# Moving the FFN down-projection slab splits of down10, down11 and down20 from Pool to ScalarE and VectorE, with the AdaLN tile schedule rearranged to match

A Trainium2 kernel in raw Bass, reviewed for correctness before it was run.

## The reference

~~~python
import jax, jax.numpy as jnp
from jax import lax
import numpy as np
D_MODEL = 1024
BATCH = 1
SEQ = 128
DEPTH = 1
DEC_BATCH = 1
DEC_SEQ = 512
PAST_LEN = 128
GRID_W = 64
RET_HEADS = 4
RET_DK = 128
RET_DV = 256
RET_CHUNK = 128
HG_HEADS = 8
HG_DK = 128
HG_DV = 128
HG_CHUNK = 32
D_FF = 2816
N_MOD = 9
ROPE_BASE = 10000.0
EPS = 1e-6
RET_QK = RET_HEADS * RET_DK
RET_V = RET_HEADS * RET_DV
HG_KW = HG_HEADS * HG_DK
HG_VW = HG_HEADS * HG_DV
SPLITS = (RET_QK, RET_QK, RET_V, RET_V, HG_KW, HG_KW, HG_KW, HG_VW, HG_VW, D_MODEL, D_MODEL)
IN_WIDTH = sum(SPLITS)
kernel_name = 'hybrid_retention_hgrn2_diffusion_step'
def rms_norm(x, w):
    xf = x.astype(jnp.float32)
    y = xf * lax.rsqrt(jnp.mean(xf * xf, axis=-1, keepdims=True) + EPS)
    return (y * w.astype(jnp.float32)).astype(x.dtype)
def head_rms(x):
    return x * lax.rsqrt(jnp.mean(x * x, axis=-1, keepdims=True) + EPS)
def modulate(x, shift, scale):
    return x * (1.0 + scale) + shift
def swiglu(h, w13, w2):
    a, b = jnp.split(h @ w13, 2, axis=-1)
    return (jax.nn.silu(a) * b) @ w2
def rope_2d(x, n_tokens):
    rows = n_tokens // GRID_W
    r, cl = jnp.meshgrid(jnp.arange(rows), jnp.arange(GRID_W), indexing='ij')
    r = r.reshape(-1).astype(jnp.float32)
    cl = cl.reshape(-1).astype(jnp.float32)
    half = x.shape[-1] // 2
    quarter = half // 2
    inv_freq = ROPE_BASE ** (-jnp.arange(quarter, dtype=jnp.float32) / quarter)
    def rot(xh, pos):
        ang = pos[:, None] * inv_freq[None, :]
        cos = jnp.cos(ang)[None, :, None, :]
        sin = jnp.sin(ang)[None, :, None, :]
        x1, x2 = jnp.split(xh, 2, axis=-1)
        return jnp.concatenate([x1 * cos - x2 * sin, x2 * cos + x1 * sin], axis=-1)
    return jnp.concatenate([rot(x[..., :half], r), rot(x[..., half:], cl)], axis=-1)
def to_chunks(x, chunk):
    b, n = x.shape[:2]
    return x.reshape(b, n // chunk, chunk, *x.shape[2:]).swapaxes(0, 1)
def from_chunks(y):
    n, b, chunk = y.shape[:3]
    return y.swapaxes(0, 1).reshape(b, n * chunk, *y.shape[3:])
def retention_scan(q, k, v, log_g, s0):
    C = RET_CHUNK
    idx = jnp.arange(C, dtype=jnp.float32)
    diff = idx[:, None] - idx[None, :]
    causal = diff >= 0
    dmat = jnp.where(causal[None], jnp.exp(jnp.where(causal, diff, 0.0)[None] * log_g[:, None, None]), 0.0)
    q_dec = jnp.exp((idx + 1.0)[:, None] * log_g[None, :])
    k_dec = jnp.exp((C - 1.0 - idx)[:, None] * log_g[None, :])
    c_dec = jnp.exp(C * log_g)
    def step(s, inp):
        qc, kc, vc = inp
        scores = jnp.einsum('bihd,bjhd->bhij', qc, kc) * dmat[None]
        o = (jnp.einsum('bhij,bjhe->bihe', scores, vc)
             + jnp.einsum('bihd,bhde->bihe', qc * q_dec[None, :, :, None], s))
        s = c_dec[None, :, None, None] * s + jnp.einsum('bjhd,bjhe->bhde', kc * k_dec[None, :, :, None], vc)
        return s, o
    s_fin, o = lax.scan(step, s0, (to_chunks(q, C), to_chunks(k, C), to_chunks(v, C)))
    return from_chunks(o), s_fin
def gla_scan(q, k, v, log_f, s0):
    C = HG_CHUNK
    tri = jnp.tril(jnp.ones((C, C), dtype=bool))[None, :, :, None, None]
    def step(s, inp):
        qc, kc, vc, gc = inp
        b = jnp.cumsum(gc, axis=1)
        diff = b[:, :, None] - b[:, None, :]
        dec = jnp.where(tri, jnp.exp(jnp.where(tri, diff, 0.0)), 0.0)
        a = jnp.einsum('bthk,bshk,btshk->bhts', qc, kc, dec)
        o = jnp.einsum('bhts,bshv->bthv', a, vc) + jnp.einsum('bthk,bhkv->bthv', qc * jnp.exp(b), s)
        b_last = b[:, -1]
        s = (jnp.exp(b_last)[..., None] * s
             + jnp.einsum('bshk,bshv->bhkv', kc * jnp.exp(b_last[:, None] - b), vc))
        return s, o
    s_fin, o = lax.scan(step, s0, (to_chunks(q, C), to_chunks(k, C), to_chunks(v, C), to_chunks(log_f, C)))
    return from_chunks(o), s_fin
def flip(t):
    return jnp.flip(t, axis=1)
def mixer(h, s0_ret, s0_hg, use_rope, lp):
    f32 = jnp.float32
    B, L, _ = h.shape
    proj = h @ lp['w_in']
    cuts = np.cumsum(SPLITS)[:-1].tolist()
    rq, rk, rv, rg, hq, hff, hfb, hi, hog, gr, gh = jnp.split(proj, cuts, axis=-1)
    rq = rq.reshape(B, L, RET_HEADS, RET_DK).astype(f32)
    rk = rk.reshape(B, L, RET_HEADS, RET_DK).astype(f32)
    rv = rv.reshape(B, L, RET_HEADS, RET_DV).astype(f32)
    if use_rope:
        rq = rope_2d(rq, L)
        rk = rope_2d(rk, L)
    rk = rk * (RET_DK ** -0.5)
    log_gam = jax.nn.log_sigmoid(lp['ret_decay'].astype(f32))
    of, sf = retention_scan(rq, rk, rv, log_gam[0], s0_ret[:, 0])
    ob, sb = retention_scan(flip(rq), flip(rk), flip(rv), log_gam[1], s0_ret[:, 1])
    o_ret = head_rms(of + flip(ob)).reshape(B, L, RET_V) * jax.nn.silu(rg.astype(f32))
    y_ret = o_ret.astype(h.dtype) @ lp['w_ret_proj']
    q = jax.nn.silu(hq.reshape(B, L, HG_HEADS, HG_DK).astype(f32)) * (HG_DK ** -0.5)
    iv = hi.reshape(B, L, HG_HEADS, HG_DV).astype(f32)
    lb = lp['lb'].reshape(2, HG_HEADS, HG_DK)
    f_f = lb[0] + (1.0 - lb[0]) * jax.nn.sigmoid(hff.reshape(B, L, HG_HEADS, HG_DK).astype(f32))
    f_b = lb[1] + (1.0 - lb[1]) * jax.nn.sigmoid(hfb.reshape(B, L, HG_HEADS, HG_DK).astype(f32))
    of2, sf2 = gla_scan(q, 1.0 - f_f, iv, jnp.log(f_f), s0_hg[:, 0])
    ob2, sb2 = gla_scan(flip(q), flip(1.0 - f_b), flip(iv), flip(jnp.log(f_b)), s0_hg[:, 1])
    o_hg = head_rms(of2 + flip(ob2)) * lp['hg_norm_w'].astype(f32).reshape(HG_HEADS, HG_DV)
    o_hg = o_hg.reshape(B, L, HG_VW) * jax.nn.silu(hog.astype(f32))
    y_hg = o_hg.astype(h.dtype) @ lp['w_hg_proj']
    merged = jax.nn.sigmoid(gr) * y_ret + jax.nn.sigmoid(gh) * y_hg
    out = merged @ lp['w_o']
    return out, jnp.stack([sf, sb], axis=1), jnp.stack([sf2, sb2], axis=1)
def trunk_layer(x, mod, s0_ret, s0_hg, use_rope, lp):
    sh1, sc1, g1, sh2, sc2, g2, sh3, sc3, g3 = jnp.split(mod, N_MOD, axis=-1)
    nw = lp['norm_w']
    x = x + 0.5 * g1 * swiglu(modulate(rms_norm(x, nw[0]), sh1, sc1), lp['ffn1_w13'], lp['ffn1_w2'])
    mix, s_ret, s_hg = mixer(modulate(rms_norm(x, nw[1]), sh2, sc2), s0_ret, s0_hg, use_rope, lp)
    x = x + g2 * mix
    x = x + 0.5 * g3 * swiglu(modulate(rms_norm(x, nw[2]), sh3, sc3), lp['ffn2_w13'], lp['ffn2_w2'])
    return x, s_ret, s_hg
def setup_inputs(seed: int = 0) -> dict:
    key = jax.random.key(seed)
    ks = jax.random.split(key, 24)
    f32 = jnp.float32
    def nrm(k, shape, scale):
        return jax.random.normal(k, shape, f32) * scale
    ret_base = jnp.asarray(np.log(2.0 ** (5.0 + np.arange(RET_HEADS)) - 1.0), f32)
    return {
        'x_prompt': nrm(ks[0], (BATCH, SEQ, D_MODEL), 1.0),
        'x_sample': nrm(ks[1], (DEC_BATCH, DEC_SEQ, D_MODEL), 1.0),
        'state_ret': nrm(ks[2], (DEC_BATCH, DEPTH, 2, RET_HEADS, RET_DK, RET_DV), 0.5),
        'state_hgrn': nrm(ks[3], (DEC_BATCH, DEPTH, 2, HG_HEADS, HG_DK, HG_DV), 0.5),
        'c': nrm(ks[4], (DEC_BATCH, D_MODEL), 1.0),
        'c_ctx': nrm(ks[5], (D_MODEL,), 1.0),
        'ada_w': nrm(ks[6], (DEPTH, D_MODEL, N_MOD * D_MODEL), 0.5 * D_MODEL ** -0.5),
        'ada_b': nrm(ks[7], (DEPTH, N_MOD * D_MODEL), 0.01),
        'norm_w': 1.0 + nrm(ks[8], (DEPTH, 3, D_MODEL), 0.01),
        'ffn1_w13': nrm(ks[9], (DEPTH, D_MODEL, 2 * D_FF), D_MODEL ** -0.5),
        'ffn1_w2': nrm(ks[10], (DEPTH, D_FF, D_MODEL), D_FF ** -0.5),
        'ffn2_w13': nrm(ks[11], (DEPTH, D_MODEL, 2 * D_FF), D_MODEL ** -0.5),
        'ffn2_w2': nrm(ks[12], (DEPTH, D_FF, D_MODEL), D_FF ** -0.5),
        'w_in': nrm(ks[13], (DEPTH, D_MODEL, IN_WIDTH), D_MODEL ** -0.5),
        'ret_decay': ret_base[None, None, :] + nrm(ks[14], (DEPTH, 2, RET_HEADS), 0.1),
        'hg_lb_logits': nrm(ks[15], (2, DEPTH + 1, HG_KW), 0.1),
        'hg_norm_w': 1.0 + nrm(ks[16], (DEPTH, HG_VW), 0.01),
        'w_ret_proj': nrm(ks[17], (DEPTH, RET_V, D_MODEL), RET_V ** -0.5),
        'w_hg_proj': nrm(ks[18], (DEPTH, HG_VW, D_MODEL), HG_VW ** -0.5),
        'w_o': nrm(ks[19], (DEPTH, D_MODEL, D_MODEL), D_MODEL ** -0.5),
        'final_norm_w': 1.0 + nrm(ks[20], (D_MODEL,), 0.01),
    }
def reference(x_prompt, x_sample, state_ret, state_hgrn, c, c_ctx, ada_w, ada_b, norm_w,
              ffn1_w13, ffn1_w2, ffn2_w13, ffn2_w2, w_in, ret_decay, hg_lb_logits, hg_norm_w,
              w_ret_proj, w_hg_proj, w_o, final_norm_w):
    f32 = jnp.float32
    lb_all = jnp.cumsum(jax.nn.softmax(hg_lb_logits.astype(f32), axis=1), axis=1)
    bp = x_prompt.shape[0]
    zero_ret = jnp.zeros((bp, 2, RET_HEADS, RET_DK, RET_DV), f32)
    zero_hg = jnp.zeros((bp, 2, HG_HEADS, HG_DK, HG_DV), f32)
    xp, xs = x_prompt, x_sample
    new_ret, new_hg = [], []
    for l in range(DEPTH):
        lp = {
            'norm_w': norm_w[l], 'ffn1_w13': ffn1_w13[l], 'ffn1_w2': ffn1_w2[l],
            'ffn2_w13': ffn2_w13[l], 'ffn2_w2': ffn2_w2[l], 'w_in': w_in[l],
            'ret_decay': ret_decay[l], 'lb': lb_all[:, l], 'hg_norm_w': hg_norm_w[l],
            'w_ret_proj': w_ret_proj[l], 'w_hg_proj': w_hg_proj[l], 'w_o': w_o[l],
        }
        mod_ctx = (jax.nn.silu(c_ctx) @ ada_w[l] + ada_b[l])[None, None, :]
        mod_lat = (jax.nn.silu(c) @ ada_w[l] + ada_b[l])[:, None, :]
        xp, s_ret, s_hg = trunk_layer(xp, mod_ctx, zero_ret, zero_hg, False, lp)
        new_ret.append(s_ret)
        new_hg.append(s_hg)
        xs, _, _ = trunk_layer(xs, mod_lat, state_ret[:, l].astype(f32), state_hgrn[:, l].astype(f32), True, lp)
    y_prompt = rms_norm(xp, final_norm_w)
    y_sample = rms_norm(xs, final_norm_w)
    new_state_ret = jnp.stack(new_ret, axis=1).astype(x_prompt.dtype)
    new_state_hgrn = jnp.stack(new_hg, axis=1).astype(x_prompt.dtype)
    return (y_prompt, y_sample, new_state_ret, new_state_hgrn)
_drawn_inputs = setup_inputs
def setup_inputs(seed=0):
    import zlib
    import numpy as np
    out = dict(_drawn_inputs(seed))
    spreads = {}
    factors = {'state_ret': 25.176,
     'state_hgrn': 31.125,
     'norm_w': 5.296,
     'hg_norm_w': 48.202,
     'final_norm_w': 34.274}
    for name, (base, spread) in spreads.items():
        noise = np.random.default_rng([zlib.crc32(name.encode()), seed]).standard_normal(out[name].shape)
        drawn = base * np.exp(spread * noise) if base else spread * noise
        out[name] = __import__('jax').numpy.asarray(drawn.astype(out[name].dtype))
    for name, factor in factors.items():
        out[name] = (out[name] * factor).astype(out[name].dtype)
    return out
~~~

## The kernel before

This version passed the check below.

Parts that the change does not touch are left out, as marked.

~~~python
from contextlib import ExitStack
import numpy as np
import concourse.bass as bass
from concourse import mybir
F32 = mybir.dt.float32
F32R = mybir.dt.float32r
U32 = mybir.dt.uint32
ALU = mybir.AluOpType
ACT = mybir.ActivationFunctionType
P = 128
D_MODEL = 1024
KT = D_MODEL // P
CTX, LAT = 128, 512
T = CTX + LAT
NT = T // P
HT = T // 2
D_FF = 2816
RET_HEADS, RET_DK, RET_DV = 4, 128, 256
HG_HEADS, HG_DK, HG_DV = 8, 128, 128
GRID_W = 64
ROPE_BASE = 10000.0
EPS = 1e-6
N_MOD = 9
LEVELS = 7
TINY = 2.0 ** -62
SH1, SC1, G1, SH2, SC2, G2, SH3, SC3, G3 = range(N_MOD)
FF_CHUNKS = (6, 8, 8)
ADA_SLOTS = 2
HEAD_ADA = 2 * KT
ADA_PLAN = (("up10", 5, 2), ("up11", 3, 2), ("down11", 2, 4),
            ("ret", RET_HEADS - 1, 2), ("gmid", 1, 20), ("up20", 3, 2))
GATE_ADA = ((0, 7), (7, 14), (14, 20))
SLOTS = 3
CREDIT = 4
PHASES = []
for _f in (1, 2):
    if _f == 2:
        PHASES += [("hg", HG_HEADS, (0, 1, 2, 0, 2), (0, 1, 0, 1, 0)),
                   ("ret", RET_HEADS, (0, 1, 2, 0, 1, 2), (0, 1, 0, 1, 0, 1)),
                   ("gpre", 1, (0, 1, 2, 1), (0, 1, 0, 1)),
                   ("gmid", KT // 2 - 1, (0, 1, 2, 1) * 2, (0, 1, 0, 1) * 2),
                   ("gend", 1, (0, 1, 2, 1), (0, 1, 0, 1)),
                   ("wo", KT // 4, (0, 2, 1, 2), (0, 1, 0, 1))]
    for _c, _n in enumerate(FF_CHUNKS):
# ... lines 45 to 49 left out
PAIRS = 8
PAIR_SLOTS = ((0, 1, 2), (1, 0, 2))
PAIR_ORDER = ("P1", "P2", "P6", "P5", "P7", "P3", "P4")
PER_PHASE = 7 * PAIRS
def pair_down(q, late):
    return f"down{q // 2 + 1}{q % 2 + late}"
PAIR_DOWNS = [pair_down(_q, 1) for _q in range(4)]
def pair_at(q, kind, j):
    return PER_PHASE * q + 7 * j + PAIR_ORDER.index(kind)
class Stream:
    def __init__(self):
# ... lines 61 to 70 left out
        for name, (steps, slot, _, base, _, _) in self.phase.items():
            for p in range(len(slot)):
# ... lines 73 to 77 left out
                self.gap[name, p] = min(gaps)
    def index(self, name, p, i):
        _, slot, _, base, _, _ = self.phase[name]
        return base + i * len(slot) + p
# ... lines 82 to 91 left out
ST = Stream()
class Ada:
    def __init__(self):
        self.first, self.each, self.total = {}, {}, 0
        for name, steps, each in ADA_PLAN:
            self.first[name], self.each[name] = self.total, each
            self.total += steps * each
    def tile(self, name, i, at):
        return self.first[name] + self.each[name] * i + at
    def slot(self, name, at):
        return (self.first[name] + at) % ADA_SLOTS
    def loads(self, name, i, at):
        return (self.first[name] + at) // ADA_SLOTS + self.each[name] // ADA_SLOTS * i + 1
    def past(self, name):
        return self.first[name] + self.each[name] * dict((n, k) for n, k, _ in ADA_PLAN)[name]
ADA = Ada()
assert ADA.total + HEAD_ADA == N_MOD * KT
C_NAMES = [("ada_b", 72), ("norm_w", 24), ("final_w", 8), ("hg_w", 8), ("lb", 32), ("decay", 8), ("kpos", 2)]
# ... lines 110 to 131 left out
def build(nc, d):
    ctx = ExitStack()
    with ctx:
        def sb(name, shape, dt=F32, scope=ctx):
            return scope.enter_context(nc.sbuf_tensor(name, shape, dt))
        def sem(name):
            return ctx.enter_context(nc.semaphore(name))
# ... lines 139 to 228 left out
        HG_EARLY = 6
# ... lines 230 to 236 left out
        acc = [ctx.enter_context(nc.psum_tensor(f"acc{g}", [P, 2, 512], F32)) for g in range(2)]
        mix = [ctx.enter_context(nc.psum_tensor(f"mix{g}", [P, 2, 512], F32)) for g in range(2)]
# ... lines 239 to 270 left out
        c12_out, c22_out, gate_out, pair_gated = sem("c12_out"), sem("c22_out"), sem("gate_out"), sem("pair_gated")
        def load_slab(sp, name, p, i):
            slot = ST.phase[name][1][p]
            sp.wait_ge(split_done, ST.slot_clear(name, p, i))
            sp.dma_start(raw[:, slot, :], d["w"][ST.index(name, p, i)]).then_inc(loaded[slot], 16)
        def split_slab(pool, name, p, i):
            slot = ST.phase[name][1][p]
            pool.wait_ge(loaded[slot], 16 * ST.loads(name, p, i))
            pool.wait_ge(slab_done, ST.slot_clear(name, p, i))
            pool.sem_inc(pool_waited, 1)
            pool.tensor_scalar(w_hi[:, slot, :], raw[:, slot, :], 1.0, 1.0, ALU.mult, ALU.mult).then_inc(hi_done, 1)
            pool.wait_ge(hi_done, ST.index(name, p, i) + 1)
            pool.tensor_tensor(w_lo[:, slot, :], raw[:, slot, :], w_hi[:, slot, :].bitcast(F32),
                               ALU.subtract).then_inc(split_done, 1)
        def split_hi_act(act, name, p, i):
            slot = ST.phase[name][1][p]
            act.wait_ge(loaded[slot], 16 * ST.loads(name, p, i))
            act.wait_ge(slab_done, ST.slot_clear(name, p, i))
            act.activation(w_hi[:, slot, :], raw[:, slot, :], ACT.Copy).then_inc(hi_done, 1)
        def split_lo_dve(dve, name, p, i):
            slot = ST.phase[name][1][p]
            dve.wait_ge(hi_done, ST.index(name, p, i) + 1)
            dve.tensor_tensor(w_lo[:, slot, :], raw[:, slot, :], w_hi[:, slot, :].bitcast(F32),
                              ALU.subtract).then_inc(split_done, 1)
        def products(pe, name, p, k, src_hi, src_lo, k_tiles=KT, banks=(0, 1)):
            _, slots, sets, _, _, _ = ST.phase[name]
            s, g = slots[p], sets[p]
            for n, (w, r) in enumerate(((w_hi, src_hi), (w_hi, src_lo), (w_lo, src_hi))):
                tile = r[k] if isinstance(r, list) else r[:, k, :]
                for b in banks:
                    last = pe.matmul(acc[g][:, b, 0:HT], w[:, s, k * P:(k + 1) * P], tile[:, b * HT:(b + 1) * HT],
                                     start=(k == 0 and n == 0), stop=(k == k_tiles - 1 and n == 2))
            if k == k_tiles - 1:
                last.then_inc(half_done if banks == (0,) else slab_done, 1)
        def project(pe, name, p, i, src_hi, src_lo, k_tiles=KT, ks=None, tiles_done=None):
            ks = ks or range(k_tiles)
            if ks[0] == 0:
                pe.wait_ge(split_done, ST.after(name, p, i))
                pe.wait_ge(evacuated[ST.phase[name][2][p]], ST.uses(name, p, i))
            for k in ks:
# ... lines 311 to 313 left out
        def project_scaled(pe, name, n, use):
            z_hi, z_lo = Z_TILES[n]
            for p in range(Z_SLABS[n]):
                s, g = ST.phase[name][1][p], ST.phase[name][2][p]
                pe.wait_ge(split_done, ST.after(name, p, 0))
                pe.wait_ge(evacuated[g], ST.uses(name, p, 0))
                if p == 0:
# ... lines 321 to 335 left out
        def tail_halves(pe, name, n, src_hi, src_lo, k_tiles, use):
            i = KT // 4 - 1
            for p in (2, 3):
                pe.wait_ge(split_done, ST.after(name, p, i))
                pe.wait_ge(evacuated[ST.phase[name][2][p]], ST.uses(name, p, i))
                for k in range(k_tiles):
# ... lines 342 to 361 left out
        def load_ada(sp, name, i, spots):
            for at in spots:
                m, slot = ADA.tile(name, i, at), ADA.slot(name, at)
                sp.wait_ge(ada_read, m + 1)
                sp.dma_start(ada_raw[:, slot, :], d["ada"][KT + m]).then_inc(ada_loaded[slot], 16)
        def ada_bias(dve, first, count, sums):
            out = mod[:].rearrange("p a k e -> p (a k) e")[:, bass.ds(first, count), :]
            bias = small["ada_b"][:, bass.ds(first, count)].unsqueeze(2).to_broadcast([P, count, 2])
# ... lines 370 to 399 left out
        def ada_tiles(dve, name, i, spots, first, last, dump):
            for at in spots:
                m, s = ADA.tile(name, i, at), ADA.slot(name, at)
                if at == first:
                    dve.wait_ge(ada_moved, m + 1)
                else:
                    dve.wait_ge(ada_read, ADA_SLOTS + m)
                dve.wait_ge(ada_loaded[s], 16 * ADA.loads(name, i, at))
                for e in range(2):
                    product = dve.tensor_tensor_reduce(out=dump, in0=ada_raw[:, s, :], in1=c_row[:, e, :],
# ... lines 410 to 415 left out
            if spots[-1] == last:
                count = last + 1 - first
                m = ADA.tile(name, i, first)
# ... lines 419 to 421 left out
        LAST = {1: "down12", 2: "wo", 3: "down22"}
        STEP = KT // 4 - 1
        NORM = {(0, None): 0, (1, None): 1, (2, None): 2, (3, 0): 3, (3, 1): 4}
        TILES = {key: KT * at for key, at in NORM.items()}
        Z_TILES = {1: (h_hi, h_lo), 2: (u_hi, u_lo)}
        Z_SLABS = {1: 4, 2: 4}
        Z_NEXT = {1: "hg", 2: "up20"}
# ... lines 429 to 743 left out
        def head_pe(pe):
# ... lines 745 to 756 left out
            for p in range(2):
                pe.wait_ge(split_done, ST.after("up10", p, 0))
                pe.wait_ge(evacuated[ST.phase["up10"][2][p]], ST.uses("up10", p, 0))
            for k in range(KT):
                pe.wait_ge(hlo_done, k + 1)
                for p in range(2):
                    products(pe, "up10", p, k, h_hi, h_lo)
        def up_act(act, f, c):
            name = f"up{f}{c}"
            act.preload_act_table_set("silu_and_others")
            with act.Fori(1 if name == "up20" else 0, FF_CHUNKS[c] // 2) as i:
                for half in range(2):
# ... lines 769 to 772 left out
                    acc_read(act, name, pb, i)
                    act.activation(u_hi[:, j, 0:T], u_full[:], ACT.Copy).then_inc(uhi_done, 1)
        def up_dve(dve, f, c, base):
            name = f"up{f}{c}"
# ... lines 777 to 793 left out
        HALF_K = KT // 2
        HALF_W = HALF_K * P
        S_AT = {"P5": 0, "P6": 1, "P7": 2, "P3": 3}
# ... lines 797 to 819 left out
        def pair_load(sp, q, j):
            if j >= 2:
                sp.wait_ge(pair_lo, pair_at(q, "P4", j - 2) + 1)
            elif q % 2:
                sp.wait_ge(pair_lo, PER_PHASE * q)
            else:
                sp.wait_ge(t_summed, 4 * HALF_K * (q // 2 + 1))
            sp.dma_start(pair_raw[:, j % 2, :], d["wp"][PAIRS * q + j]).then_inc(pair_loaded[j % 2], 16)
        def load_gate_ada(sp, i, n):
            lo, hi = GATE_ADA[i]
            if lo + n < hi:
                load_ada(sp, "gmid", 0, (lo + n,))
        def load_pairs(sp, q, then=None):
            for j in range(PAIRS):
                pair_load(sp, q, j)
                if j == 1 and then:
                    then()
                if q == 0 and 0 < j < 7:
                    load_ada(sp, "up11", (j - 1) // 2, ((j - 1) % 2,))
        def pair_ready(eng, q, j):
            eng.wait_ge(pair_loaded[j % 2], 16 * (PAIRS // 2 * q + j // 2 + 1))
        def pair_sum_pool(pool, q, j, kind):
            n = 4 * (PAIRS * q + j) + S_AT[kind]
            pair_ready(pool, q, j)
            if n >= 4:
                qq, jj = (q, j - 1) if j else (q - 1, PAIRS - 1)
                pool.wait_ge(pair_lo, pair_at(qq, kind, jj) + 1)
            if kind == "P6":
                pool.wait_ge(pair_summed, n)
            if kind == "P3":
                pool.wait_ge(pair_summed, n - 1)
# ... lines 851 to 855 left out
        def pair_hi_act(act, q, j, kind):
            n = pair_at(q, kind, j) - PER_PHASE * q
            if kind in S_AT:
                act.wait_ge(pair_summed, 4 * (PAIRS * q + j) + S_AT[kind] + 1)
            else:
                pair_ready(act, q, j)
            if n < 6:
                act.wait_ge(slab_done, ST.after(pair_down(q, 0), (0, 2, 3)[n // 2], STEP))
            else:
                act.wait_ge(pair_done, PER_PHASE * q + n - 5)
            slot, lo = pair_half(q, kind, j)
            act.activation(w_hi[:, slot, lo:lo + HALF_W], pair_weight(j, kind), ACT.Copy).then_inc(pair_hi, 1)
        def pair_lo_dve(dve, q, j, kind):
            dve.wait_ge(pair_hi, pair_at(q, kind, j) + 1)
            if kind in S_AT:
                dve.wait_ge(pair_summed, 4 * (PAIRS * q + j) + S_AT[kind] + 1)
            slot, lo = pair_half(q, kind, j)
            dve.tensor_tensor(w_lo[:, slot, lo:lo + HALF_W], pair_weight(j, kind),
                              w_hi[:, slot, lo:lo + HALF_W].bitcast(F32), ALU.subtract).then_inc(pair_lo, 1)
        def pair_product(pe, q, j, kind):
            slot, lo = pair_half(q, kind, j)
# ... lines 877 to 879 left out
            for k in range(HALF_K):
                cols = slice(lo + k * P, lo + (k + 1) * P)
                for n, (w, t) in enumerate(((w_hi, hi), (w_hi, low), (w_lo, hi))):
                    last = pe.matmul(bank, w[:, slot, cols], t[:, k, :], start=(k == 0 and n == 0),
                                     stop=(k == HALF_K - 1 and n == 2))
            last.then_inc(pair_done, 1)
        def pair_pe(pe, q):
            down = pair_down(q, 1)
            for j in range(PAIRS):
# ... lines 889 to 892 left out
                if j == 0:
                    pe.wait_ge(evacuated[0], ST.uses(down, 0, 0))
                if m:
                    pe.wait_ge(c11_out, m)
                pair_product(pe, q, j, "P2")
                if q % 2 == 0 and j == 0:
                    pe.wait_ge(t_lo_done, HALF_K * (q // 2 + 1))
                pair_product(pe, q, j, "P6")
                if j == 0:
                    pe.wait_ge(evacuated[1], ST.uses(down, 1, 0))
                if m:
                    pe.wait_ge(c22_out, m)
                pair_product(pe, q, j, "P5")
                pair_product(pe, q, j, "P7")
                pair_product(pe, q, j, "P3")
                pair_product(pe, q, j, "P4")
        def pair_base(q):
            return u_base(q // 2 + 1, q % 2 + 1)
        def pair_quarters(j):
            return pair_out[j % 2].rearrange("p (a b) n -> p a b n", b=2)
        def both(ap):
            return ap.unsqueeze(1).to_broadcast([P, 2, HT])
        DUMPED = {(0, j): ADA.first["up11"] + j - 1 for j in range(2, PAIRS)}
        DUMPED[1, 0] = ADA.past("down11")
        def pair_c11_dve(dve, q, j):
            dve.wait_ge(pair_done, pair_at(q, "P6", j) + 1)
            dve.wait_ge(p1_out, PAIRS * q + j + 1)
            dve.wait_ge(ulo_done, pair_base(q) + j)
            if (q, j) in DUMPED:
                dve.wait_ge(ada_read, ADA_SLOTS + DUMPED[q, j])
            dve.tensor_tensor(pair_quarters(j)[:, :, 0, :], both(pair_p1), acc_v[0], ALU.add).then_inc(c11_out, 1)
        def pair_u3_dve(dve, q, j):
            dve.wait_ge(pair_done, pair_at(q, "P7", j) + 1)
            dve.wait_ge(c11_out, PAIRS * q + j + 1)
            dve.tensor_tensor(pair_quarters(j)[:, :, 1, :], both(pair_out[j % 2][:, 2, :]), acc_v[1], ALU.add).then_inc(u3_out, 1)
        def pair_c12_dve(dve, q, j):
            m = PAIRS * q + j
            dve.wait_ge(pair_done, pair_at(q, "P4", j) + 1)
            dve.wait_ge(u3_out, m + 1)
            dve.tensor_tensor(pair_out[j % 2][:, 1:3, :], pair_quarters(j)[:, :, 1, :], mix_v[0], ALU.add).then_inc(c12_out, 1)
            dve.wait_ge(c12_out, m + 1)
            last = pair_out[j % 2][:, 3, :]
            dve.tensor_tensor(last, last, acc[1][:, 0, 0:HT], ALU.add).then_inc(c22_out, 1)
        def pair_linear(j):
            return pair_out[j % 2][:, 0:2, :]
        def pair_gate(j):
            return pair_out[j % 2][:, 2:4, :]
        def pair_gated_dve(dve, q, j):
            dve.wait_ge(gate_out, PAIRS * q + j + 1)
            dve.tensor_tensor(pair_linear(j), pair_linear(j), pair_gate(j), ALU.mult).then_inc(pair_gated, 1)
        def pair_ulo_dve(dve, q, j):
# ... lines 944 to 946 left out
        def pair_p1_act(act, q, j):
            m = PAIRS * q + j
            act.wait_ge(pair_done, pair_at(q, "P1", j) + 1)
            if m:
                act.wait_ge(c11_out, m)
            act.activation(pair_p1, mix[1][:, j % 2, 0:HT], ACT.Copy).then_inc(p1_out, 1)
        def pair_gate_act(act, q, j):
            act.wait_ge(c22_out, PAIRS * q + j + 1)
            act.activation(pair_gate(j), pair_gate(j), ACT.Silu).then_inc(gate_out, 1)
        def pair_uhi_act(act, q, j):
            act.wait_ge(pair_gated, PAIRS * q + j + 1)
            act.activation(halves(u_hi[:, j, 0:T]), pair_linear(j), ACT.Copy).then_inc(uhi_done, 1)
        def pair_act(act, q):
            act.preload_act_table_set("silu_and_others")
# ... lines 961 to 977 left out
            pair_uhi_act(act, q, PAIRS - 1)
        def pair_begin_dve(dve, q):
            pair_lo_dve(dve, q, 0, "P1")
            pair_lo_dve(dve, q, 0, "P2")
            pair_lo_dve(dve, q, 0, "P6")
        def pair_dve(dve, q):
            pair_lo_dve(dve, q, 0, "P5")
            pair_lo_dve(dve, q, 0, "P7")
            for j in range(PAIRS):
                more = j + 1 < PAIRS
                pair_lo_dve(dve, q, j, "P3")
                if j:
                    pair_c12_dve(dve, q, j - 1)
                pair_lo_dve(dve, q, j, "P4")
                if more:
                    pair_lo_dve(dve, q, j + 1, "P1")
                if j:
                    pair_gated_dve(dve, q, j - 1)
                pair_c11_dve(dve, q, j)
                if more:
                    pair_lo_dve(dve, q, j + 1, "P2")
                if j:
                    pair_ulo_dve(dve, q, j - 1)
                if q == 0 and 0 < j < 7:
                    dve.wait_ge(ulo_done, pair_base(q) + j + 1)
                    ada_tiles(dve, "up11", (j - 1) // 2, ((j - 1) % 2,), 0, 1, pair_dump[(j - 1) % 2])
                if more:
                    pair_lo_dve(dve, q, j + 1, "P6")
                pair_u3_dve(dve, q, j)
                if more:
                    pair_lo_dve(dve, q, j + 1, "P5")
                    pair_lo_dve(dve, q, j + 1, "P7")
            pair_c12_dve(dve, q, PAIRS - 1)
            pair_gated_dve(dve, q, PAIRS - 1)
            pair_ulo_dve(dve, q, PAIRS - 1)
        def token_sums_dve(dve, f, k):
            dve.wait_ge(h_full, KT * (f - 1) + HALF_K + k + 1)
            k_at = HALF_K * (f - 1) + k
            if k_at:
                dve.wait_ge(t_lo_done, k_at)
            b11, b12 = x_norm[:, k, 0:HT], x_norm[:, k, HT:T]
            b21, b22 = x_norm[:, HALF_K + k, 0:HT], x_norm[:, HALF_K + k, HT:T]
            dve.tensor_tensor(t_sum[:, 0, :], b12, b11, ALU.subtract).then_inc(t_summed, 1)
            dve.tensor_tensor(t_sum[:, 2, :], b22, b12, ALU.subtract).then_inc(t_summed, 1)
            dve.wait_ge(t_summed, 4 * k_at + 1)
            dve.tensor_tensor(t_sum[:, 1, :], b22, t_sum[:, 0, :], ALU.subtract).then_inc(t_summed, 1)
            dve.wait_ge(t_summed, 4 * k_at + 3)
            dve.tensor_tensor(t_sum[:, 3, :], b21, t_sum[:, 1, :], ALU.subtract).then_inc(t_summed, 1)
        def token_lo_dve(dve, f, k):
            k_at = HALF_K * (f - 1) + k
            dve.wait_ge(t_hi_done, k_at + 1)
            dve.wait_ge(t_summed, 4 * k_at + 4)
            dve.tensor_tensor(t_lo[:, :, k, :], t_sum[:, 0:3, :], t_hi[:, :, k, :].bitcast(F32), ALU.subtract)
            dve.tensor_tensor(h_lo[:, k, HT:T], t_sum[:, 3, :], h_hi[:, k, HT:T].bitcast(F32), ALU.subtract).then_inc(t_lo_done, 1)
        def token_sums_act(act, f):
            act.wait_ge(hlo_done, TILES[2 * f - 2, None] + KT)
            for k in range(HALF_K):
                for tile in (k, HALF_K + k):
                    for lo, hi, e in segments(None):
                        last = act.activation(x_norm[:, tile, lo:hi], x_norm[:, tile, lo:hi], ACT.Identity,
                                              bias=mod[:, 6 * f - 6, tile, e:e + 1])
                    last.then_inc(h_full, 1)
            for k in range(HALF_K):
                act.wait_ge(t_summed, 4 * (HALF_K * (f - 1) + k) + 4)
                act.activation(t_hi[:, :, k, :], t_sum[:, 0:3, :], ACT.Copy)
                act.activation(h_hi[:, k, HT:T], t_sum[:, 3, :], ACT.Copy).then_inc(t_hi_done, 1)
        def down_dve(dve, f, c):
            name, part = f"down{f}{c}", G1 if f == 1 else G3
            pieces = small_chain(dve) if (f, c) == (1, 1) else iter(())
            for i in range(KT // 4):
                for p in range(4):
                    residual_tile(dve, name, i, p, part)
                    for _ in range((3, 2, 2, 1)[p]):
                        next(pieces, None)
                    k = 4 * i + p
                    if c == 0 and 0 < k <= HALF_K:
                        token_lo_dve(dve, f, k - 1)
                    if c == 0 and k < HALF_K:
                        token_sums_dve(dve, f, k)
                    if (f, c, i, p) == (1, 1, 0, 0):
                        dve.wait_ge(ulo_done, u_base(f, c + 1) + 1)
                    if (f, c) == (1, 1):
                        ada_tiles(dve, name, i, (p,), 0, 3, pair_dump[0])
                    if (i, p) == (STEP, 2):
                        pair_begin_dve(dve, 2 * (f - 1) + c)
        def ff_pe(pe, f, c, base, use):
            name = f"up{f}{c}"
            if c == 0:
                if f == 2:
                    project_scaled(pe, name, 2, Uses.norm3[1])
                    for p in range(4):
                        project(pe, name, p, 1, h_hi, h_lo, tiles_done=None if p else (hlo_done, TILES[2, None]))
                else:
                    project(pe, name, 2, 0, h_hi, h_lo)
                    project(pe, name, 3, 0, h_hi, h_lo)
            q = 2 * (f - 1) + c - 1
            if c:
# ... lines 1075 to 1080 left out
            for i in range(KT // 4):
                for p in range(2 if (f, c, i) == (2, 2, STEP) else 4):
                    if c and i == 0 and p < 2:
                        pe.wait_ge((c11_out, c22_out)[p], PAIRS * (q + 1))
                    project(pe, name, p, i, u_hi, u_lo, FF_CHUNKS[c],
                            tiles_done=(ulo_done, base + 1) if i == p == 0 else None)
# ... lines 1087 to 1090 left out
        def make_scale(dve, n):
            dve.wait_ge(ada_moved, 1 + ADA.past("down11" if n == 1 else "gmid"))
            sc = mod[:, 3 * n + 1, :, :]
            nw = small["norm_w"][:, KT * n:KT * (n + 1)].unsqueeze(2).to_broadcast([P, KT, 2])
            dve.scalar_tensor_tensor(out=sc, in0=sc, scalar=1.0, in1=nw, op0=ALU.add, op1=ALU.mult).then_inc(coef_done, 1)
        def make_gate(dve, n):
            dve.wait_ge(ada_moved, 1 + (KT, ADA.past("gmid"), ADA.total)[n])
            g = mod[:, 3 * n + 2, :, :]
            dve.tensor_scalar(g, g, 1.0 if n == 1 else 0.5, None, ALU.mult).then_inc(coef_done, 1)
# ... lines 1100 to 1130 left out
            step(dve.tensor_tensor(log_u, log_u, is_zero, ALU.add))
            step(dve.scalar_tensor_tensor(out=log_gam[:], in0=z, scalar=0.0, in1=log_u, op0=ALU.min, op1=ALU.subtract))
            yield
            step(dve.tensor_tensor(total, e0, e1, ALU.add))
            step(dve.reciprocal(total, total))
            step(dve.tensor_tensor(lb[:].rearrange("p (w k) -> p w k", w=2), e0, total, ALU.mult))
            step(dve.tensor_scalar(lb_rest[:], lb[:], -1.0, 1.0, ALU.mult, ALU.add))
        def small_chain_act(act):
            act.wait_ge(small_done, 4)
            act.activation(soft[:, 1, :], soft[:, 1, :], ACT.Exp)
            act.activation(soft[:, 2, :], soft[:, 2, :], ACT.Exp)
            act.activation(gam_tmp[:, 0, :], gam_tmp[:, 0, :], ACT.Exp, scale=-1.0).then_inc(small_act, 1)
            act.wait_ge(small_done, 5)
            act.activation(gam_tmp[:, 2, :], gam_tmp[:, 1, :], ACT.Ln).then_inc(small_act, 1)
            act.wait_ge(small_done, 14)
            for w in range(2):
                cols = slice(RET_HEADS * w, RET_HEADS * (w + 1))
                act.activation(k_decay[:, cols], log_gam[:, cols], ACT.Exp, scale=small["kpos"][:, w:w + 1])
            act.activation(c_decay[:], log_gam[:], ACT.Exp, scale=float(P))
        F_, B_, Q_, O_, V_ = range(5)
        hg_sig, hg_gate, hg_key, hg_query, hg_og = (sem("hg_" + n) for n in ("sig", "gate", "key", "query", "og"))
        hg_ln, hg_scan, hg_arg, hg_exp, hg_qk = (sem("hg_" + n) for n in ("ln", "scan", "arg", "exp", "qk"))
        hg_lev, hg_ktok, hg_kv, hg_state = (sem("hg_" + n) for n in ("lev", "ktok", "kv", "state"))
        hg_o, hg_osq, hg_ss, hg_rstd, hg_out = (sem("hg_" + n) for n in ("o", "osq", "ss", "rstd", "out"))
        hg_vt, hg_sin_ld, hg_dec, hg_fin = (sem("hg_" + n) for n in ("vt", "sin", "dec", "fin"))
        hg_keyed = sem("hg_keyed")
        N_ARG = LEVELS + 2
        N_QK = LEVELS + 3
# ... lines 1159 to 1162 left out
        def hg_evac(act, h, p):
# ... lines 1164 to 1173 left out
            g = ST.phase["hg"][2][p]
            act.activation(halves(pre[:, p, :]), acc_v[g], ACT.Copy).then_inc(evacuated[g], 1)
        def hg_start_act(act, h, squares=None, evac=None):
            again = not (isinstance(h, int) and h == 0)
# ... lines 1178 to 1205 left out
        def hg_act(act, m, h, next_evac, slabs):
# ... lines 1207 to 1209 left out
            act.wait_ge(hg_vt, m + 1)
            act.activation(v_tok[:].rearrange("p c t -> p (c t)"), mix_r[0][:, 0:T], ACT.Copy).then_inc(mixed[0], 1)
            for u in range(LEVELS):
                act.wait_ge(hg_arg, N_ARG * m + u + 1)
# ... lines 1214 to 1230 left out
            for n in range(2):
                act.wait_ge(hg_ktok, 2 * m + n + 1)
                act.activation(k_tok[:, n].rearrange("p c t -> p (c t)"), mix_r[n][:, 0:4 * P],
                               ACT.Copy).then_inc(mixed[n], 1)
            for slab in slabs[3:]:
                split_hi_act(act, *slab)
# ... lines 1237 to 1285 left out
        def split_hg(pool):
            for p in range(2):
                split_slab(pool, "hg", p, 0)
            pool.wait_ge(hi_done, ST.index("hg", 1, 1))
            pool.wait_ge(split_done, ST.index("hg", 1, 1) + CREDIT)
            split_slab(pool, "hg", 1, 1)
        def hg_slabs(h):
            return [("hg", p, h) for p in range(2, 5)] + [("hg", p, h + 1) for p in range(2)]
        RET_SLABS = [("ret", p, 0) for p in range(2, 6)]
# ... lines 1295 to 1401 left out
        HG_TILES = ((0, 1, 2, 3), (0, 2, 3, 4))
# ... lines 1403 to 1580 left out
        def ret_turn_dve(dve, m):
# ... lines 1582 to 1585 left out
            for w, (p, dst) in enumerate(((K_, 0), (Q2_, 1))):
# ... lines 1587 to 1589 left out
                dve.tensor_tensor(r_tmp[:, w, :], r_swap[:, w, :], sin[:], ALU.mult).then_inc(rt_tmp, 1)
                dve.wait_ge(rt_tmp, w + 1 if first else RET_HEADS + 2 * m + w + 1)
                dve.tensor_tensor(r_rot[:, dst, :], r_rot[:, dst, :], r_tmp[:, w, :], ALU.add).then_inc(rt_kq, 1)
        def ret_dve(dve, m, last):
# ... lines 1594 to 1714 left out
        def _(sp):
# ... lines 1716 to 1736 left out
            sp.dma_start(ident[:], d["ident"]).then_inc(in_tab, 16)
            load_slab(sp, "up10", 3, 0)
            load_ada(sp, "up10", 0, (0, 1))
            for i in range(1, FF_CHUNKS[0] // 2):
                for p in range(4):
                    load_slab(sp, "up10", p, i)
                    if p % 2:
                        load_ada(sp, "up10", 2 * i - 1 + p // 2, (0, 1))
            for i in range(KT // 4):
                for p in range(4):
                    load_slab(sp, "down10", p, i)
            load_pairs(sp, 0)
            for i in range(KT // 4):
                for p in range(4):
                    load_slab(sp, "down11", p, i)
                    if 4 * i + p >= 2:
                        n = 4 * i + p - 2
                        load_ada(sp, "down11", n // 4, (n % 4,))
            load_pairs(sp, 1, lambda: load_ada(sp, "down11", 1, (2, 3)))
            for i in range(KT // 4):
                for p in range(4):
                    load_slab(sp, "down12", p, i)
            with sp.Fori(0, HG_HEADS) as i:
                for p in range(5):
                    load_slab(sp, "hg", p, i)
            for p in range(6):
                load_slab(sp, "ret", p, 0)
            with sp.Fori(1, RET_HEADS) as i:
                for p in range(6):
                    load_slab(sp, "ret", p, i)
                    if p in (2, 3):
# ... lines 1768 to 1803 left out
        def _(pool):
            pool.sem_inc(split_done, CREDIT)
            for name, steps, slots, _ in PHASES:
                if name == "hg":
                    split_hg(pool)
                    pool.wait_ge(hi_done, ST.index("ret", 0, 1))
                    pool.wait_ge(split_done, ST.index("ret", 0, 1) + CREDIT)
                elif name == "up10":
                    pool.wait_ge(hi_done, ST.index(name, 3, 0))
                    pool.wait_ge(split_done, ST.index(name, 3, 0) + CREDIT)
                    split_slab(pool, name, 3, 0)
                    with pool.Fori(1, steps) as i:
                        for p in range(len(slots)):
                            split_slab(pool, name, p, i)
                elif name == "up20":
                    for p in range(2):
                        split_slab(pool, name, p, 0)
                    pool.wait_ge(hi_done, ST.index(name, 1, 1))
                    pool.wait_ge(split_done, ST.index(name, 1, 1) + CREDIT)
                    for p in range(1, 4):
                        split_slab(pool, name, p, 1)
                    with pool.Fori(2, steps) as i:
                        for p in range(len(slots)):
                            split_slab(pool, name, p, i)
                elif name in PAIR_DOWNS:
                    q = PAIR_DOWNS.index(name)
                    for j in range(PAIRS):
                        for kind in ("P5", "P6", "P7", "P3"):
                            pair_sum_pool(pool, q, j, kind)
                    for p in range(4):
                        if p < 3:
                            pool.wait_ge(pair_done, PER_PHASE * (q + 1) - 4 + 2 * p)
                        split_slab(pool, name, p, 0)
                    with pool.Fori(1, steps) as i:
                        for p in range(len(slots)):
                            split_slab(pool, name, p, i)
                else:
                    with pool.Fori(1 if name == "ret" else 0, steps) as i:
                        for p in range(len(slots)):
                            split_slab(pool, name, p, i)
        @block.tensor
        def _(pe):
            pe.sem_inc(slab_done, CREDIT)
            pe.sem_inc(evacuated[0], 1)
            pe.sem_inc(evacuated[1], 1)
            pe.sem_inc(mixed[0], 1)
            pe.sem_inc(mixed[1], 1)
            pe.wait_ge(ones_set, 1)
# ... lines 1852 to 1910 left out
        def _(act):
            act.sem_inc(states_out, 16)
            act.dma_start(c_row[:].rearrange("p e k -> p (e k)"), d["in_c"].to_broadcast([P, 2 * D_MODEL])).then_inc(in_crow, 16)
            for n, w in C_NAMES[:2]:
                act.dma_start(small[n][:], d["in_" + n]).then_inc(in_small, 16)
            act.wait_ge(in_c, 16)
            act.activation(c_col[:], c_col[:], ACT.Silu).then_inc(silu_col_done, 1)
            act.wait_ge(in_crow, 16)
            act.activation(c_row[:], c_row[:], ACT.Silu).then_inc(silu_done, 1)
            head_act(act)
            up_act(act, 1, 0)
            token_sums_act(act, 1)
            pair_act(act, 0)
            small_chain_act(act)
            pair_act(act, 1)
            act.wait_ge(coef_done, 2)
            norm2_act(act)
            act.preload_act_table_set("sigmoid_and_others")
            act.wait_ge(hlo_done, TILES[1, None] + KT)
            act.dma_start(masks[:].rearrange("p u t -> p (u t)"), d["masks"]).then_inc(masks_in, 16)
            hg_start_act(act, 0)
            act.wait_ge(hi_done, ST.index("hg", 2, 1))
            with act.Fori(1, HG_HEADS) as h:
                hg_act(act, h - 1, h, lambda p: hg_evac(act, h, p), hg_slabs(h))
            hg_act(act, HG_HEADS - 1, None, lambda p: ret_evac(act, 0, p), RET_SLABS)
            ret_rope_load(act)
# ... lines 1937 to 1946 left out
            for k in range(HG_EARLY, KT):
                act.activation(hg_hi[k], o_hg[:, k, :], ACT.Copy).then_inc(part_hi, 1)
            for k in range(KT):
                act.activation(ret_hi_tiles[k], o_ret[:, k, :], ACT.Copy).then_inc(part_hi, 1)
            with act.Fori(1, KT // 2) as n:
                for odd in range(2):
                    for p in range(2):
                        gate_evac(act, p, n, odd)
            for k in range(KT):
                act.wait_ge(merge_done, k + 2)
                act.activation(h_hi[:, k, 0:T], merged_tile(k), ACT.Copy).then_inc(part_hi, 1)
            act.wait_ge(coef_done, 4)
            norm3_act(act)
# ... lines 1960 to 1965 left out
        def _(dve):
# ... lines 1967 to 1987 left out
            dve.wait_ge(masks_in, 16)
            dve.wait_ge(split_done, ST.index("hg", 2, 1) + CREDIT)
            with dve.Fori(1, HG_HEADS) as h:
                hg_dve(dve, h - 1, h, hg_slabs(h))
# ... lines 1992 to 2038 left out
def kernel(**inputs):
# ... lines 2040 to 2088 left out
    for n, v in arrays.items():
        d[n] = nc.dram_tensor(n + "_dram", v.shape, mybir.dt.from_np(v.dtype), kind="ExternalInput").ap()
    for n, shape in outs.items():
        d[n] = nc.dram_tensor(n + "_dram", shape, F32, kind="ExternalOutput").ap()
# ... lines 2093 to 2100 left out
~~~

## The change

The change takes most of the high/low weight splitting for `down10`, `down20` and `down11` off the Pool engine. Pool keeps the first two slabs of each phase, ScalarE makes the high halves of the other six, and VectorE makes the low halves between residual tiles. In the six-tile down phases ScalarE and VectorE split only the 768 columns they use. Token sums, the small decay/softmax chain and the AdaLN tiles are spread differently over the steps, so that VectorE and ScalarE can feed the tensor engine and Pool can start the pair sums earlier.

~~~diff
--- before.py
+++ after.py
@@ -26,10 +26,11 @@
 SH1, SC1, G1, SH2, SC2, G2, SH3, SC3, G3 = range(N_MOD)
 FF_CHUNKS = (6, 8, 8)
 ADA_SLOTS = 2
 HEAD_ADA = 2 * KT
-ADA_PLAN = (("up10", 5, 2), ("up11", 3, 2), ("down11", 2, 4),
+ADA_PLAN = (("up10", 5, 2), ("up11", 1, 2), ("down11", 1, 12),
             ("ret", RET_HEADS - 1, 2), ("gmid", 1, 20), ("up20", 3, 2))
+DOWN_ADA = (0, 1, 3, 4, 6, 8, 10, 11, 12)
 GATE_ADA = ((0, 7), (7, 14), (14, 20))
 SLOTS = 3
 CREDIT = 4
 PHASES = []
@@ -285,13 +286,15 @@
         def split_hi_act(act, name, p, i):
             slot = ST.phase[name][1][p]
             act.wait_ge(loaded[slot], 16 * ST.loads(name, p, i))
             act.wait_ge(slab_done, ST.slot_clear(name, p, i))
-            act.activation(w_hi[:, slot, :], raw[:, slot, :], ACT.Copy).then_inc(hi_done, 1)
+            wide = slice(0, FF_CHUNKS[0] * P if name in ("down10", "down20") else KT * P)
+            act.activation(w_hi[:, slot, wide], raw[:, slot, wide], ACT.Copy).then_inc(hi_done, 1)
         def split_lo_dve(dve, name, p, i):
             slot = ST.phase[name][1][p]
             dve.wait_ge(hi_done, ST.index(name, p, i) + 1)
-            dve.tensor_tensor(w_lo[:, slot, :], raw[:, slot, :], w_hi[:, slot, :].bitcast(F32),
+            wide = slice(0, FF_CHUNKS[0] * P if name in ("down10", "down20") else KT * P)
+            dve.tensor_tensor(w_lo[:, slot, wide], raw[:, slot, wide], w_hi[:, slot, wide].bitcast(F32),
                               ALU.subtract).then_inc(split_done, 1)
         def products(pe, name, p, k, src_hi, src_lo, k_tiles=KT, banks=(0, 1)):
             _, slots, sets, _, _, _ = ST.phase[name]
             s, g = slots[p], sets[p]
@@ -833,10 +836,10 @@
             for j in range(PAIRS):
                 pair_load(sp, q, j)
                 if j == 1 and then:
                     then()
-                if q == 0 and 0 < j < 7:
-                    load_ada(sp, "up11", (j - 1) // 2, ((j - 1) % 2,))
+                if q == 0 and j == 1:
+                    load_ada(sp, "up11", 0, (0, 1))
         def pair_ready(eng, q, j):
             eng.wait_ge(pair_loaded[j % 2], 16 * (PAIRS // 2 * q + j // 2 + 1))
         def pair_sum_pool(pool, q, j, kind):
             n = 4 * (PAIRS * q + j) + S_AT[kind]
@@ -911,10 +914,9 @@
         def pair_quarters(j):
             return pair_out[j % 2].rearrange("p (a b) n -> p a b n", b=2)
         def both(ap):
             return ap.unsqueeze(1).to_broadcast([P, 2, HT])
-        DUMPED = {(0, j): ADA.first["up11"] + j - 1 for j in range(2, PAIRS)}
-        DUMPED[1, 0] = ADA.past("down11")
+        DUMPED = {(0, 4): ADA.first["up11"] + 1, (0, 6): ADA.past("up11"), (1, 0): ADA.past("down11")}
         def pair_c11_dve(dve, q, j):
             dve.wait_ge(pair_done, pair_at(q, "P6", j) + 1)
             dve.wait_ge(p1_out, PAIRS * q + j + 1)
             dve.wait_ge(ulo_done, pair_base(q) + j)
@@ -997,11 +999,11 @@
                 if more:
                     pair_lo_dve(dve, q, j + 1, "P2")
                 if j:
                     pair_ulo_dve(dve, q, j - 1)
-                if q == 0 and 0 < j < 7:
+                if q == 0 and j in (3, 5):
                     dve.wait_ge(ulo_done, pair_base(q) + j + 1)
-                    ada_tiles(dve, "up11", (j - 1) // 2, ((j - 1) % 2,), 0, 1, pair_dump[(j - 1) % 2])
+                    ada_tiles(dve, "up11", 0, (j // 2 - 1,), 0, 1, pair_dump[(j - 1) % 2])
                 if more:
                     pair_lo_dve(dve, q, j + 1, "P6")
                 pair_u3_dve(dve, q, j)
                 if more:
@@ -1036,31 +1038,47 @@
                     for lo, hi, e in segments(None):
                         last = act.activation(x_norm[:, tile, lo:hi], x_norm[:, tile, lo:hi], ACT.Identity,
                                               bias=mod[:, 6 * f - 6, tile, e:e + 1])
                     last.then_inc(h_full, 1)
-            for k in range(HALF_K):
-                act.wait_ge(t_summed, 4 * (HALF_K * (f - 1) + k) + 4)
-                act.activation(t_hi[:, :, k, :], t_sum[:, 0:3, :], ACT.Copy)
-                act.activation(h_hi[:, k, HT:T], t_sum[:, 3, :], ACT.Copy).then_inc(t_hi_done, 1)
+            name = f"down{f}0"
+            act.wait_ge(hi_done, ST.index(name, 2, 0))
+            for n in range(KT - 2):
+                split_hi_act(act, name, (n + 2) % 4, (n + 2) // 4)
+                if n in TOKEN_SUMS:
+                    k = TOKEN_SUMS.index(n)
+                    act.wait_ge(t_summed, 4 * (HALF_K * (f - 1) + k) + 4)
+                    act.activation(t_hi[:, :, k, :], t_sum[:, 0:3, :], ACT.Copy)
+                    act.activation(h_hi[:, k, HT:T], t_sum[:, 3, :], ACT.Copy).then_inc(t_hi_done, 1)
+        def down11_act(act):
+            act.wait_ge(hi_done, ST.index("down11", 2, 0))
+            act.wait_ge(pair_done, PER_PHASE)
+            chain = small_chain_act(act)
+            for n in range(KT - 2):
+                split_hi_act(act, "down11", (n + 2) % 4, (n + 2) // 4)
+                if n in (0, 1, 3):
+                    next(chain, None)
+        TOKEN_SUMS, TOKEN_LOWS = (0, 1, 3, 4), (1, 2, 4, 5)
         def down_dve(dve, f, c):
             name, part = f"down{f}{c}", G1 if f == 1 else G3
             pieces = small_chain(dve) if (f, c) == (1, 1) else iter(())
-            for i in range(KT // 4):
-                for p in range(4):
-                    residual_tile(dve, name, i, p, part)
-                    for _ in range((3, 2, 2, 1)[p]):
-                        next(pieces, None)
-                    k = 4 * i + p
-                    if c == 0 and 0 < k <= HALF_K:
-                        token_lo_dve(dve, f, k - 1)
-                    if c == 0 and k < HALF_K:
-                        token_sums_dve(dve, f, k)
-                    if (f, c, i, p) == (1, 1, 0, 0):
+            for n in range(KT):
+                i, p = n // 4, n % 4
+                residual_tile(dve, name, i, p, part)
+                if (f, c) != (2, 1) and n < KT - 2:
+                    split_lo_dve(dve, name, (n + 2) % 4, (n + 2) // 4)
+                for _ in range((3, 2, 2, 1)[p]):
+                    next(pieces, None)
+                if c == 0 and n in TOKEN_LOWS:
+                    token_lo_dve(dve, f, TOKEN_LOWS.index(n))
+                if c == 0 and n in TOKEN_SUMS:
+                    token_sums_dve(dve, f, TOKEN_SUMS.index(n))
+                if (f, c) == (1, 1):
+                    if n == 0:
                         dve.wait_ge(ulo_done, u_base(f, c + 1) + 1)
-                    if (f, c) == (1, 1):
-                        ada_tiles(dve, name, i, (p,), 0, 3, pair_dump[0])
-                    if (i, p) == (STEP, 2):
-                        pair_begin_dve(dve, 2 * (f - 1) + c)
+                    for at in range(DOWN_ADA[n], DOWN_ADA[n + 1]):
+                        ada_tiles(dve, name, 0, (at,), at - at % 4, at - at % 4 + 3, pair_dump[0])
+                if n == 6:
+                    pair_begin_dve(dve, 2 * (f - 1) + c)
         def ff_pe(pe, f, c, base, use):
             name = f"up{f}{c}"
             if c == 0:
                 if f == 2:
@@ -1139,10 +1157,12 @@
             act.wait_ge(small_done, 4)
             act.activation(soft[:, 1, :], soft[:, 1, :], ACT.Exp)
             act.activation(soft[:, 2, :], soft[:, 2, :], ACT.Exp)
             act.activation(gam_tmp[:, 0, :], gam_tmp[:, 0, :], ACT.Exp, scale=-1.0).then_inc(small_act, 1)
+            yield
             act.wait_ge(small_done, 5)
             act.activation(gam_tmp[:, 2, :], gam_tmp[:, 1, :], ACT.Ln).then_inc(small_act, 1)
+            yield
             act.wait_ge(small_done, 14)
             for w in range(2):
                 cols = slice(RET_HEADS * w, RET_HEADS * (w + 1))
                 act.activation(k_decay[:, cols], log_gam[:, cols], ACT.Exp, scale=small["kpos"][:, w:w + 1])
@@ -1745,15 +1765,12 @@
             for i in range(KT // 4):
                 for p in range(4):
                     load_slab(sp, "down10", p, i)
             load_pairs(sp, 0)
-            for i in range(KT // 4):
-                for p in range(4):
-                    load_slab(sp, "down11", p, i)
-                    if 4 * i + p >= 2:
-                        n = 4 * i + p - 2
-                        load_ada(sp, "down11", n // 4, (n % 4,))
-            load_pairs(sp, 1, lambda: load_ada(sp, "down11", 1, (2, 3)))
+            for n in range(KT):
+                load_slab(sp, "down11", n % 4, n // 4)
+                load_ada(sp, "down11", 0, {2: (0, 1), 4: (2,), 5: (3, 4), 6: (5,), 7: (6, 7)}.get(n, ()))
+            load_pairs(sp, 1, lambda: load_ada(sp, "down11", 0, range(8, 12)))
             for i in range(KT // 4):
                 for p in range(4):
                     load_slab(sp, "down12", p, i)
             with sp.Fori(0, HG_HEADS) as i:
@@ -1824,20 +1841,26 @@
                         split_slab(pool, name, p, 1)
                     with pool.Fori(2, steps) as i:
                         for p in range(len(slots)):
                             split_slab(pool, name, p, i)
+                elif name in ("down10", "down20"):
+                    for p in range(2):
+                        split_slab(pool, name, p, 0)
                 elif name in PAIR_DOWNS:
                     q = PAIR_DOWNS.index(name)
                     for j in range(PAIRS):
                         for kind in ("P5", "P6", "P7", "P3"):
                             pair_sum_pool(pool, q, j, kind)
-                    for p in range(4):
+                    pool.wait_ge(hi_done, ST.index(name, 0, 0))
+                    pool.wait_ge(split_done, ST.index(name, 0, 0) + CREDIT)
+                    for p in range(2 if name == "down11" else 4):
                         if p < 3:
                             pool.wait_ge(pair_done, PER_PHASE * (q + 1) - 4 + 2 * p)
                         split_slab(pool, name, p, 0)
-                    with pool.Fori(1, steps) as i:
-                        for p in range(len(slots)):
-                            split_slab(pool, name, p, i)
+                    if name != "down11":
+                        with pool.Fori(1, steps) as i:
+                            for p in range(len(slots)):
+                                split_slab(pool, name, p, i)
                 else:
                     with pool.Fori(1 if name == "ret" else 0, steps) as i:
                         for p in range(len(slots)):
                             split_slab(pool, name, p, i)
@@ -1920,9 +1943,9 @@
             head_act(act)
             up_act(act, 1, 0)
             token_sums_act(act, 1)
             pair_act(act, 0)
-            small_chain_act(act)
+            down11_act(act)
             pair_act(act, 1)
             act.wait_ge(coef_done, 2)
             norm2_act(act)
             act.preload_act_table_set("sigmoid_and_others")
~~~

## The check

The check is the build for the chip, then a run in the instruction-level simulator with its race detector on. The run must end, and the outputs must be finite and agree with the reference within bounds. The ways it can end:

A. it passes
B. a data race: two accesses to the same memory (SBUF, PSUM or DRAM) that nothing orders, a PSUM bank conflict among them
C. a semaphore race: a wait that different increments can meet, or an increment or clear that is not ordered with a wait and can change what the wait sees
D. deadlock or hang: instructions wait on each other for ever, whether the build finds the cycle, the simulator stops, or the run times out
E. NaN or inf turns up in an output or on the way
F. wrong values: finite, but they differ from the reference by more than the check allows
G. a read of memory that was never written or still holds another tile's data, or an access out of bounds
H. the build refuses the kernel: no space, an operand or instruction that the hardware rules do not allow, or a check of the builder such as low-precision accumulation
I. the chip stops the program with an error

## The review, before the run

**Least trusted place: `split_done` passing from Pool to VectorE.** Let b be the index of slab 0 of `down10`. Handover waits elsewhere use `ST.index(...) + CREDIT`, so with all earlier slabs split, `split_done` is b+4. Pool's low split of slab 0 makes it b+5. The tensor engine's wait for slab 1 is then b+6, and Pool's low split of slab 1 should supply that count.

VectorE now also increments this semaphore. At n=0 it runs `residual_tile` for slab 0, then `split_lo_dve` for slab 2. What orders that increment after Pool's slab-1 increment?
- `residual_tile` appears to wait only for slab 0's product. `project` waits per slab, so slab 0 finishing says nothing about slab 1's split.
- `split_lo_dve` waits `hi_done` ≥ index+1. ScalarE supplied that after `act.wait_ge(hi_done, ST.index(name, 2, 0))`, which needs only Pool's slab-1 **high** copy. Pool issues the slab-1 subtract after that copy.
- The raw load and slot-clear waits for slab 2 concern its own slot. `PAIR_SLOTS` and `(0, 2, 3)[n // 2]` imply `down10` slots (0,2,1,2), so slabs 1 and 2 do not share one. Slab 3 reuses slab 1's slot and is ordered; slab 2 is not.

So b+6 can be met either by Pool's slab 1 or by VectorE's slab 2. In the second case the tensor engine may read `w_lo` of slab 1 too early, and the slab-3 load may overwrite `raw` while Pool still reads it. `down11` and `down20` have the same hole.

In simulated time Pool probably wins, because VectorE first waits for a whole slab of matmuls. That is timing, not ordering. The margin is not structural: by the Trainium skill's GPSIMD Engine Reference, a two-input elementwise op there takes about twice VectorE's time.

The older handover has `dve.wait_ge(split_done, ST.index("hg", 2, 1) + CREDIT)`. Here ScalarE and Pool received handover waits, but `down_dve` shows none.

**`hi_done`: safe.** ScalarE waits for Pool's two high copies. Pool waits for both `hi_done` and `split_done` at the next phase's base before splitting again.

**Deadlock in `down10`/`down20`: none found.** ScalarE's copy of slab n+2 needs at most slab n finished, and VectorE has already passed that product. Token sums at n=0,1,3,4 and lows at n=1,2,4,5 alternate, so `t_sum` is rewritten only after the preceding low.

**AdaLN counts: safe.** 10+2+12+6+20+6 = 56, plus 16 is 72. `down11` starts at 12 and ends at 24 as before. `DOWN_ADA` processes 1,2,1,2,2,2,1,1 tiles. A load needs the tile two earlier: tile 2 needs tile 0 (n=0), tile 5 needs tile 3 (n=2), tiles 8 and 9 need 6 and 7 (n=4), tiles 10 and 11 need 8 and 9 (n=5). Each is finished before VectorE waits for that load. Groups of four keep `first` and `last` consistent.

**Dump reuse: safe.** j=3 and j=5 both write `pair_dump[0]`. `DUMPED` makes c11 at j=4 wait for `ada_read` 13 and at j=6 for 14; phase 1 waits for 26.

**Small chain: probably safe.** ScalarE blocks on `small_done` 4, 5 and 14 after high copies 2, 3 and 5. VectorE must reach 4 within three pieces, 5 within five and 14 within eight. The (3,2,2,1) schedule gives eight pieces, and log_gam sits before the last yield, which fits. The hidden pieces leave a small deadlock risk.

**Narrow split: safe.** Six tiles read exactly 768 columns, and the pair halves rewrite their own columns.

**Earlier pair sums: probably safe.** `pair_ready` carries `t_summed`, and later sums wait on `pair_lo`.

**Numerics, shapes, PSUM:** arithmetic and banks are unchanged.

Chances: A 24, B 6, C 61, D 5, E 0, F 1, G 1, H 1, I 1.

Forecast: C.

## The result

The version failed with a semaphore race.

~~~text
SemaphoreRace: DVE (I-13870) increments semaphore 104:split_done from 18 to 19 and is not ordered after SP (I-128)'s wait for it >= 18, which can be met by Pool (I-815) (incremented it to 18) and also by this update: on hardware the wait may pass after either.
~~~

## The repair

A later version passed the same check. Against the failing version:

~~~diff
--- before.py
+++ after.py
@@ -1057,18 +1057,20 @@
                 if n in (0, 1, 3):
                     next(chain, None)
         TOKEN_SUMS, TOKEN_LOWS = (0, 1, 3, 4), (1, 2, 4, 5)
         def down_dve(dve, f, c):
             name, part = f"down{f}{c}", G1 if f == 1 else G3
             pieces = small_chain(dve) if (f, c) == (1, 1) else iter(())
             for n in range(KT):
                 i, p = n // 4, n % 4
                 residual_tile(dve, name, i, p, part)
+                if n == 0 and (f, c) != (2, 1):
+                    dve.wait_ge(split_done, ST.index(name, 2, 0) + CREDIT)
                 if (f, c) != (2, 1) and n < KT - 2:
                     split_lo_dve(dve, name, (n + 2) % 4, (n + 2) // 4)
                 for _ in range((3, 2, 2, 1)[p]):
                     next(pieces, None)
                 if c == 0 and n in TOKEN_LOWS:
                     token_lo_dve(dve, f, TOKEN_LOWS.index(n))
                 if c == 0 and n in TOKEN_SUMS:
                     token_sums_dve(dve, f, TOKEN_SUMS.index(n))
                 if (f, c) == (1, 1):
~~~

## Why

**The fault.** The change gives `split_done` a second incrementing engine inside each of three phases. Pool still splits slabs 0 and 1 (`for p in range(2): split_slab(pool, name, p, 0)`). VectorE now splits the other six through `split_lo_dve(dve, name, (n + 2) % 4, (n + 2) // 4)`, which ends in `.then_inc(split_done, 1)`. Nothing makes VectorE's first increment wait for Pool's last one.

**The numbers.** The semaphore starts at CREDIT = 4. The phase `up10` has `FF_CHUNKS[0] // 2` = 3 steps of four slabs, which is 12 slabs. If `up10` is the first phase, `down10` starts at index 12, and `split_done` is 16 when `up10` is fully split. Pool's slab 0 makes it 17 and slab 1 makes it 18. VectorE's slab 2 makes it 19. These are the values in the message: Pool "incremented it to 18" and DVE goes "from 18 to 19".

The wait that was hit belongs to SP. In the code printed, SP waits on this semaphore only through `sp.wait_ge(split_done, ST.slot_clear(name, p, i))` in `load_slab`. The body of `slot_clear` and the slots of the down phases are left out. A count of 18 fits the load of slab 3 into the slot that slab 1 used, since slab 1 is index 13 and 13 + 1 + 4 = 18.

**Why another order is possible.** Before its first increment of the phase, VectorE has done `residual_tile` for slab 0 and waited for `hi_done` of slab 2. The body of `residual_tile` is left out, but it appears to need only slab 0's product. ScalarE gave that `hi_done` after `act.wait_ge(hi_done, ST.index(name, 2, 0))`, which proves that Pool's **high** copy of slab 1 is done. Pool's subtract for slab 1 comes later in `split_slab`.

VectorE's increment could therefore land while Pool's slab-1 subtract is still running. The count would then be 17 + 1 = 18 without slab 1. SP could reload `raw` of that slot while Pool reads it. If `ST.after` also asks for 18 for slab 1, the tensor engine could read `w_lo` of slab 1 too early. In the simulated run Pool came first, so the checker reported only that the wait may be met by either.

**The repair.** Two lines are added: the condition for n == 0, and `dve.wait_ge(split_done, ST.index(name, 2, 0) + CREDIT)`. For `down10` this is 14 + 4 = 18. With VectorE held back, 18 can be reached only through Pool's two subtracts. VectorE's update then always finds at least 18 and can no longer satisfy that wait. This is a cure, because the bad order itself is excluded.

One wait per phase is enough. After it, VectorE is the only engine that increments until the phase ends. Pool's return in the next phase is already covered by `pool.wait_ge(split_done, ST.index(name, 0, 0) + CREDIT)` in the `PAIR_DOWNS` branch. The condition `(f, c) != (2, 1)` is that of the split itself, so `down11` and `down20`, built the same way, get the same wait.

The narrow split, `DOWN_ADA`, `DUMPED`, the generator form of `small_chain_act` and the SP load order are unchanged in the version that passed, so none of them alone makes the check fail.

**Not settled.** The message covers one wait. Whether the tensor engine's wait, or the same places in `down11` and `down20`, would have been reported next was not run.

## On a chip

It could do harm if VectorE's increment overtook Pool's slab-1 subtract: SP could overwrite `raw` under that subtract, and the result could be wrong weights without any error. The Trainium skill's page "The Big Picture" says that the engines run in parallel and synchronise only through semaphores, and the code has no ordering wait there. The simulated run had Pool first, and no run shows whether a chip would ever reverse the order.

## The review in hindsight

The review named the cause and the letter. The deciding step was to ask what orders VectorE's slab-2 increment after Pool's slab-1 increment, and to see that ScalarE's wait "needs only Pool's slab-1 **high** copy". It also saw that ScalarE and Pool had received handover waits while `down_dve` had none. The missing wait has the same form as the older `dve.wait_ge(split_done, ST.index("hg", 2, 1) + CREDIT)`, and the repair adds one of that form. Its b+6 is 18 for `down10`, the number in the message.

There is one real flaw. It says "Slab 3 reuses slab 1's slot and is ordered". That order rests on SP's wait before the slab-3 load and on slab 1's product, and SP's appears to be the very wait that VectorE can satisfy. Its next paragraph says that this load may overwrite `raw` while Pool still reads it, so the two statements do not agree. It put the tensor engine's wait first, while the checker reported SP's.

## What to carry to other kernels

When work that increments a counting semaphore moves from one engine to another in the middle of a sequence, make the new engine wait for the exact count the old one leaves before its first increment. Check each counter separately: here a handover wait on `hi_done` did not prove that Pool's last `split_done` increment had happened. A run in which the increments happen to come in the intended order does not show that they are ordered.
